# A change to a kernel

A Trainium2 kernel in raw Bass. Each change is traced through the code before it is run; then its result is given, and at the end why.

## The inputs

From the reference program:

~~~python
D_MODEL = 1024
BATCH = 1
SEQ = 512
DEPTH = 1
GRID_W = 64
CTX_LEN = 256
D_MIX = D_MODEL
ML_HEADS = 4
ML_HEAD_DIM = 128
ML_WIDTH = ML_HEADS * ML_HEAD_DIM
HG_HEADS = 4
HG_HEAD_DIM = 128
HG_WIDTH = HG_HEADS * HG_HEAD_DIM
ML_COLS = 4 * ML_WIDTH + 4 * ML_HEADS
HG_COLS = 5 * HG_WIDTH
IN_COLS = ML_COLS + HG_COLS
CONV_W = 3
D_FF = 2816
ML_CHUNK = 64
HG_CHUNK = 32
N_MOD = 6
EPS = 1e-6
F32 = jnp.float32
DEPTH_2 = 2
SB_HEADS = 4
SB_HEAD_DIM = 64
Q_BLOCK = 128
RET_HEADS = 4
RET_QK_DIM = 64
RET_V_DIM = 128
RET_CHUNK = 128
ROPE_BASE = 10000.0
POOL_GROUPS = 4
POOL_GROUP_DIM = 64
POOL_WINDOWS = (2, 4, 8, 16)
N_BRANCHES = 3
SB_W = SB_HEADS * SB_HEAD_DIM
RET_QK_W = RET_HEADS * RET_QK_DIM
RET_V_W = RET_HEADS * RET_V_DIM
POOL_W = POOL_GROUPS * POOL_GROUP_DIM
SPLITS = (SB_W, SB_W, SB_W, RET_QK_W, RET_QK_W, RET_V_W, RET_V_W, POOL_W, N_BRANCHES * D_MODEL)
D_IN = SB_W * 3 + RET_QK_W * 2 + RET_V_W * 2 + POOL_W + N_BRANCHES * D_MODEL
def setup_inputs(seed=0):
    out = dict(first_inputs(seed))
    for name, value in second_inputs(seed + 1).items():
        if name != "x":
            out[name + "_2"] = value
    return out
def setup_inputs(seed=0):
    import zlib
    import numpy as np
    out = dict(_drawn_inputs(seed))
    spreads = {}
    factors = {'mlstm_norm_w': 3.033,
     'hgrn_lb_logits': 8.0,
     'g_ffn1_2': 4.332,
     'pool_scale_2': 23.045,
     'g_ffn2_2': 38.364,
     'g_final_2': 22.72,
     'g_mix_2': 4.499}
    for name, (base, spread) in spreads.items():
        noise = np.random.default_rng([zlib.crc32(name.encode()), seed]).standard_normal(out[name].shape)
        drawn = base * np.exp(spread * noise) if base else spread * noise
        out[name] = __import__('jax').numpy.asarray(drawn.astype(out[name].dtype))
    for name, factor in factors.items():
        out[name] = (out[name] * factor).astype(out[name].dtype)
    return out
~~~

## The kernel

This version passes the check below. Parts that the changes do not touch are left out, as marked.

~~~python
from contextlib import ExitStack
import concourse.bass as bass
import numpy as np
from concourse import mybir
F32 = mybir.dt.float32
F32R = mybir.dt.float32r
U8 = mybir.dt.uint8
ALU = mybir.AluOpType
ACT = mybir.ActivationFunctionType
P = 128
D = 1024
KD = D // P
T = 512
# ... lines 14 to 17 left out
SLAB = 256
SB_HEADS, SB_DIM = 4, 64
RET_HEADS, RET_DIM = 4, 64
TT = T // P
# ... lines 22 to 29 left out
CT = 256
CTT = CT // P
TA = T + CT
TAT = TA // P
GRID = (T // 64, 64)
ML_HEADS, HG_HEADS = 4, 4
HEAD_DIM = 128
HEAD_SCALE = HEAD_DIM ** -0.5
ML_W = ML_HEADS * HEAD_DIM
HG_AT = 4 * ML_W + 4 * ML_HEADS
N_MOD = 6
MOD_TILES = N_MOD * KD
MOD_W = 2 * D
# ... lines 43 to 48 stand in the diff
       + [(n, HG_AT + o + e) for n, o in (("hq", 0), ("zf", ML_W), ("zb", 2 * ML_W), ("hv", 3 * ML_W), ("hg", 4 * ML_W)) for e in (0, SLAB)])
MV_AT, GATE_AT, MO_AT, CONV_SLABS = (1, 8), 2, (5, 9), (0, 4, 6, 7)
IN1_SLABS = len(IN1)
OUT1_SLABS = D // SLAB
# ... lines 53 to 63 left out
for i_, (name_, _) in enumerate(IN1):
# ... lines 65 to 90 left out
LATC = (slice(CT, TA), slice(0, T))
# ... lines 92 to 97 left out
def build(nc, io):
    with ExitStack() as ctx:
        base = [(nc.sbuf_base + 63) // 64 * 64]
        def place(name, shape, dt, at=None):
            size = int(np.prod(shape[1:])) * (1 if dt == U8 else 4)
            if at is None:
                at = base[0]
                base[0] = (at + size + 63) // 64 * 64
            return nc.alloc_sbuf_tensor_at(name, shape, dt, offset=at)
        def sem(name):
            return ctx.enter_context(nc.semaphore(name))
# ... lines 109 to 112 left out
        raw = [place(f"raw{b}", [P, 8, SLAB], F32) for b in range(2)]
# ... lines 114 to 116 left out
        TILE = 4 * T
        modraw = [place(f"modraw{k}", [P, MOD_W], F32, arena + (12 + 4 * k) * TILE if k < 7 else raw_at - 8 * TILE) for k in range(KD)]
# ... lines 119 to 126 left out
        ident = place("ident", [P, P], F32)
# ... lines 128 to 142 left out
        gcol = place("gcol", [P, 2, TAT, ML_HEADS], F32)
        VW = HEAD_DIM + 1
        nought = place("nought", [1, 2 * VW], mybir.dt.bfloat16, pad_at + 4416)
        emt = place("emt", [P, 2, TT, ML_HEADS], F32)
        def tile_at(name, shape, n, dt=F32):
            return place(name, shape, dt, int(arena + n * TILE))
        ch = tile_at("ch", [P, KD, CT], 0, F32R)
        cl = tile_at("cl", [P, KD, CT], 4, F32R)
        cx = tile_at("cx", [P, KD, CT], 8)
        modrow = [place("modrow0", [P, MOD_W // 4], F32, raw_at - 4 * TILE), place("modrow1", [P, MOD_W // 4], F32, int(raw_at - 2.25 * TILE))]
        mq = tile_at("mq", [P, ML_HEADS, T], 8)
# ... lines 154 to 164 stand in the diff
        mlraw = place("mlraw", [P, 2, TT, VW], F32, pad_at)
        ysum = place("ysum", [P, TT, HEAD_DIM], F32, scratch + 4 * TILE)
        ysq = place("ysq", [P, TT, HEAD_DIM], F32, scratch + 5 * TILE)
        den = place("den", [P, 2, TT], F32, pad_at + 4160)
# ... lines 169 to 171 left out
        cacc = [place(f"cacc{t}", [P, TA], F32, scratch + 2 * t * TILE) for t in range(2)]
# ... lines 173 to 175 left out
        hv = tile_at("hv", [P, TAT, ML_W], 12)
        hz = [tile_at(f"hz{d}", [P, HG_HEADS, TA], 18 + 6 * d) for d in range(2)]
        hg = tile_at("hg", [P, HG_HEADS, T], 0)
        hf = [place("hf0", [P, HG_HEADS, TA], F32, scratch), tile_at("hf1", [P, HG_HEADS, TA], 30)]
        resetm = place("resetm", [P, TA], F32, pad_at)
        ptmp = tile_at("ptmp", [P, TA], 5.5)
        pend = place("pend", [P, 2, HG_HEADS, TAT], F32, pad_at + 2 * TILE)
        epend = place("epend", [P, 2, HG_HEADS, TAT], F32, pad_at + 2 * TILE + 256)
# ... lines 184 to 220 left out
        sp_ = tile_at("sp", [P, LIVE_ALL], 27)
# ... lines 222 to 254 left out
        pm = [ctx.enter_context(nc.psum_tensor(f"pm{b}", [P, 2, T], F32)) for b in range(2)]
        pa = [ctx.enter_context(nc.psum_tensor(f"pa{b}", [P, T], F32)) for b in range(4)]
        raw_loaded = [sem("raw_loaded0"), sem("raw_loaded1")]
# ... lines 258 to 264 left out
        x_loaded, ctx_loaded = sem("x_loaded"), sem("ctx_loaded")
        mod_row, mod_turned = sem("mod_row"), sem("mod_turned")
        mod_loaded, mod_used, mod_in, mod_done, lb_step, lb_exp = (
# ... lines 268 to 271 left out
        gates_copied, gact, gstep, gtr, gcol_done = (
            sem("gates_copied"), sem("gact"), sem("gstep"), sem("gtr"), sem("gcol_done"))
        mb_ready, mb_copied, ms_ready, w_pre, w_exp, w_rest, a_made, nd_acc = (
            sem("mb_ready"), sem("mb_copied"), sem("ms_ready"), sem("w_pre"), sem("w_exp"), sem("w_rest"), sem("a_made"), sem("nd_acc"))
        ml_den, ml_scaled, ml_sum, ml_sq, ml_ss, ml_rstd, ml_unit, ml_turned, ml_h = (
# ... lines 277 to 308 left out
        def cols(name, at, n=1):
# ... lines 310 to 340 left out
        def conv_channels(c):
            name, at = IN1[CONV_SLABS[c]]
            return at // P
        def mod_turned_to(n):
            tiles = slice(MOD_TILES1 * n, MOD_TILES1 * n + MOD_TILES1)
            bias = cols("b_mod", MOD_TILES1 * n, MOD_TILES1).rearrange("p (g t o) -> p t g o", g=4, o=1).to_broadcast([P, 4, 4, 2])
# ... lines 347 to 374 left out
        def slab_view(w, l, c0):
            return w[l].rearrange("(k p) n -> p k n", p=P)[:, :, c0:c0 + SLAB] if isinstance(c0, int) else \
                w[l].rearrange("(k p) n -> p k n", p=P)[:, :, bass.ds(c0, SLAB)]
        block = ctx.enter_context(nc.Block())
        @block.sync
        def _(sp):
            def down_loads(s1, w):
                with sp.Fori(0, KD // 2) as j:
                    for b in range(2):
                        for i in range(2):
                            sp.wait_ge(split_done, s1 + 2 * b + i - 1 + 4 * j)
                            sp.sem_inc(stick, 1)
                            sp.dma_start(raw[i][:].rearrange("p k n -> p (k n)")[:, 0:DOWN_K * P].rearrange("p (k n) -> p k n", n=P),
                                         w[b][:, :, bass.ds(2 * P * j + P * i, P)]).then_inc(raw_loaded[i], 16)
# ... lines 389 to 400 stand in the diff
                if i >= 2:
                    sp.wait_ge(split_done, 2 + i - 1)
                if name == "gate":
                    sp.dma_start(raw[i % 2][:].rearrange("p k n -> p (k n)")[:, 0:KD // 2 * P], io["w_gate"][c0]).then_inc(raw_loaded[i % 2], 16)
                else:
                    sp.dma_start(raw[i % 2][:], slab_view(io["w_in"], 0, c0)).then_inc(raw_loaded[i % 2], 16)
            for i in range(KD, MOD_LOADS):
# ... lines 408 to 411 left out
                sp.dma_start(raw[i % 2][:].rearrange("p k n -> p (k n)"), wm[i % KD][:, MOD_W * (i // KD):MOD_W * (i // KD) + MOD_W]).then_inc(mod_loaded[i % 2], 16)
            for i in range(OUT1_SLABS):
# ... lines 414 to 417 left out
                sp.dma_start(raw[i % 2][:], slab_view(io["w_out"], 0, SLAB * i)).then_inc(raw_loaded[i % 2], 16)
            with sp.Fori(0, UP_STEPS) as j:
                for b in range(2):
                    sp.wait_ge(split_done, UP1_AT + b - 1 + 2 * j)
                    sp.sem_inc(stick, 1)
                    sp.dma_start(raw[b][:], slab_view(io["w_up"], 0, FF * b + SLAB * j)).then_inc(raw_loaded[b], 16)
            down1 = io["w_down"][0].rearrange("(h k p) n -> h p k n", p=P, h=2)
            for n in range(2 * KD):
                i, b, g = n % 4, n // 4 % 2, n // 8
                sp.wait_ge(split_done, DOWN1_AT + n - 1)
                sp.dma_start(raw[n % 2][:].rearrange("p k n -> p (k n)")[:, 0:DOWN_K * P].rearrange("p (k n) -> p k n", n=P),
                             down1[b][:, :, P * (4 * g + i):P * (4 * g + i) + P]).then_inc(raw_loaded[n % 2], 16)
            def ffn(l, f):
                w1, w3, w2 = (io[f"{n}_ffn{f + 1}_2"] for n in ("w1", "w3", "w2"))
                s0 = ffn_slab(l, f)
                with sp.Fori(0, UP_STEPS) as j:
                    for b, w in ((0, w1), (1, w3)):
                        sp.wait_ge(split_done, s0 + b - 1 + 2 * j)
                        sp.sem_inc(stick, 1)
                        sp.dma_start(raw[b][:], slab_view(w, l, SLAB * j)).then_inc(raw_loaded[b], 16)
# ... lines 438 to 440 left out
            def mix(l):
# ... lines 442 to 445 left out
                for i, c0 in enumerate(order):
                    sp.wait_ge(split_done, s0 + i - 1)
                    sp.dma_start(raw[i % 2][:], slab_view(win, l, c0)).then_inc(raw_loaded[i % 2], 16)
                with sp.Fori(0, 4) as j:
                    for g in range(3):
                        sp.wait_ge(split_done, s0 + 10 + g - 1 + 4 * j)
                        sp.sem_inc(stick, 1)
                        sp.dma_start(raw[g % 2][:], slab_view(win, l, COL["gate"] + g * D + SLAB * j)).then_inc(raw_loaded[g % 2], 16)
                    sp.wait_ge(split_done, s0 + 13 - 1 + 4 * j)
                    sp.sem_inc(stick, 1)
                    for k0, n, name in ((0, 2, "sb"), (2, 4, "ret"), (6, 2, "pool")):
                        sp.dma_start(raw[1][:, k0:k0 + n, :], slab_view(io[f"w_branch_{name}_2"], l, SLAB * j)).then_inc(raw_loaded[1], 16)
                with sp.Fori(0, 2) as j:
                    for b in range(2):
                        sp.wait_ge(split_done, s0 + 26 + b - 1 + 2 * j)
                        sp.sem_inc(stick, 1)
                        sp.dma_start(raw[b][:], slab_view(io["w_out_2"], l, SLAB * (2 * j + b))).then_inc(raw_loaded[b], 16)
# ... lines 463 to 480 left out
        def _(pool):
# ... lines 482 to 486 left out
            def split(idx, b, loaded, n=8 * SLAB):
                pool.wait_ge(raw_loaded[b], 16 * loaded)
# ... lines 489 to 562 left out
            def hidden_low(q, j):
                pool.wait_ge(hidden_done, 2 + 2 * j)
                pool.sem_inc(tick, 1)
                at = slice(2 * j, 2 * j + 2) if isinstance(j, int) else bass.ds(2 * j, 2)
# ... lines 567 to 600 left out
        def act_high(k, gain):
            at = bass.ds(k, 1)
# ... lines 603 to 613 left out
        def act_root(act, n, W=T, rstd=rstd):
            nc.scalar.preload_act_table_set("natural_log_exp_and_others")
            act.wait_ge(sq_summed, n + 1)
            nc.scalar.activation(rstd[:, 0:W], pa[0][:, 0:W], ACT.Ln, bias=eps[:], scale=1.0 / D).then_inc(std_done, 1)
            act.wait_ge(std_done, n + 1)
            nc.scalar.activation(rstd[:, 0:W], rstd[:, 0:W], ACT.Exp, scale=-0.5).then_inc(rstd_done, 1)
        @block.scalar
        def _(act):
# ... lines 622 to 625 left out
            nc.scalar.activation(lbe[:], lbe[:], ACT.Exp).then_inc(lb_exp, 1)
# ... lines 627 to 629 left out
            def head_root(h, bank):
                act.wait_ge(t_ss, h + 1)
                nc.scalar.activation(head_sq(h), bank, ACT.Ln, bias=eps[:], scale=1.0 / HEAD_DIM).then_inc(t_std, 1)
                act.wait_ge(t_std, 2 * h + 1)
                nc.scalar.activation(bank, head_sq(h), ACT.Exp, scale=-0.5).then_inc(t_std, 1)
            def head_high(h):
                act.wait_ge(t_step, h + 1)
                nc.scalar.activation(yh_h[:, h, 0:T], hq[:, h, :], ACT.Copy).then_inc(t_hi, 1)
            def first():
                nc.scalar.preload_act_table_set("natural_log_exp_and_others")
                for n, (src, loaded, w) in enumerate(((x, x_loaded, T), (cx, ctx_loaded, CT))):
# ... lines 641 to 643 left out
                    nc.scalar.activation(std[:, 0:w], pa[n][:, 0:w], ACT.Ln, bias=eps[:], scale=1.0 / D).then_inc(std_done, 1)
                    act.wait_ge(std_done, n + 1)
                    nc.scalar.activation(pa[n][:, 0:w], std[:, 0:w], ACT.Exp, scale=-0.5).then_inc(rstd_done, 1)
# ... lines 647 to 649 left out
                nc.scalar.activation(modrow[0][:], pm[1][:, 0, :], ACT.Copy).then_inc(mod_row, 1)
                act.wait_ge(mod_done, 1)
                for n, (hi, w) in enumerate(((hh, T), (ch, CT))):
                    for k in range(KD):
                        act.wait_ge(hn_done, 8 * n + k + 1)
                        nc.scalar.activation(hi[:, k, :], pa[2 + k % 2][:, 0:w], ACT.Identity, bias=mod_col(0, k, n)).then_inc(hh_done, 1)
                def tokens(i, lat, ctx_):
                    p = IN1_P[i]
                    act.wait_ge(slab_used, 2 + i + 1)
                    nc.scalar.activation(lat, pm[p][:].rearrange("p a (b c) -> p (a b) c", b=2), ACT.Copy).then_inc(pm_free[p], 1)
                    nc.scalar.activation(ctx_, pa[p][:].rearrange("p (b c) -> p b c", b=2), ACT.Copy).then_inc(ctx_free[p], 1)
                def values(i, e):
# ... lines 662 to 664 left out
                    nc.scalar.activation(mv[:, 0:TT, hs, 0:HEAD_DIM], pm[p][:].rearrange("p a (b h c) -> p (a b) h c", b=2, h=2), ACT.Copy).then_inc(
                        pm_free[p], 1)
                    nc.scalar.activation(mv[:, TT:TAT, hs, 0:HEAD_DIM], pa[p][:].rearrange("p (b h c) -> p b h c", b=2, h=2), ACT.Copy).then_inc(
                        ctx_free[p], 1)
                def centre(c):
# ... lines 670 to 674 left out
                    for t, ctx_ in ((0, False), (0, True), (1, True), (1, False)) if is_k else ((0, False), (1, False)):
                        src, dst = (pa[p][:, CT * t:CT * t + CT], cacc[t][:, T:TA]) if ctx_ else (pm[p][:, t, :], cacc[t][:, 0:T])
                        nc.scalar.activation(dst, src, ACT.Copy, scale=cols("ml_conv", 8 * 4 + conv_channels(c) + t)).then_inc(ml_centre, 1)
# ... lines 678 to 693 left out
                for g in range(4):
                    d, rows = g // 2, slice(32 * g, 32 * g + 4)
                    dst = (GI, GF)[g % 2][d]
                    gb = col[0:4, COL_AT["gate_b"] + g:COL_AT["gate_b"] + g + 1]
                    nc.scalar.activation(dst[:, LATC[d]], pm[g_p][rows, 0, :], ACT.Identity, bias=gb).then_inc(gates_copied, 1)
                    nc.scalar.activation(dst[:, CTXC[d]], pa[g_p][rows, 0:CT], ACT.Identity, bias=gb).then_inc(gates_copied, 1)
                nc.scalar.preload_act_table_set("natural_log_exp_and_others")
                act.wait_ge(gates_copied, 8)
# ... lines 702 to 723 stand in the diff
                nc.scalar.preload_act_table_set("natural_log_exp_and_others")
                def maxima(h):
                    for d in range(2):
                        act.wait_ge(mb_ready, 2 * h + d + 1)
# ... lines 728 to 731 left out
                        nc.scalar.activation(nmb[h % 2][d][:], pa[2 + d][:], ACT.Copy).then_inc(mb_copied, 1)
                def weights(h, i):
                    s = TAT * h + i
                    for d in range(2):
                        r, w, n = 2 * s + d, wt[d][s % 2], nmb[h % 2][d]
                        act.wait_ge(mb_copied, 2 * h + d + 1)
                        if s >= 2:
                            act.wait_ge(a_made, r - 3)
                        if i < 2:
                            nc.scalar.activation(w[:], n[:], ACT.Exp, scale=-1.0, bias=gcol[:, d, TT + i, h:h + 1]).then_inc(w_exp, 1)
# ... lines 742 to 744 left out
                        if c.stop > c.start:
                            nc.scalar.activation(w[:, c], n[:, c], ACT.Exp, scale=-1.0, bias=gcol[:, d, j, h:h + 1]).then_inc(w_rest, 1)
                        act.wait_ge(w_pre, 8 * h + 2 * j + d + 1)
                        nc.scalar.activation(w[:, dg], w[:, dg], ACT.Exp, scale=-1.0).then_inc(w_exp, 1)
                def taken(h):
                    for d in range(2):
# ... lines 751 to 753 left out
                        nc.scalar.activation(mlraw[:, d].rearrange("p (a b) c -> p a (b c)", b=2), pm[d][:, :, 0:2 * VW], ACT.Copy).then_inc(pm_free[d], 1)
                def scaled(h):
# ... lines 756 to 758 left out
                    for t in range(TT):
                        nc.scalar.activation(ysum[:, t, :], mlraw[:, 0, t, 0:HEAD_DIM], ACT.Copy, scale=rec[:, 0, t:t + 1]).then_inc(ml_scaled, 1)
# ... lines 761 to 765 left out
                def rooted(h):
                    act.wait_ge(ml_ss, h + 1)
                    if h:
                        act.wait_ge(ml_unit, h)
# ... lines 770 to 776 stand in the diff
                        weights(h, i)
                        if h == 0 and i == 0:
                            values(MV_AT[1], 1)
                        if h == 0 and i == 1:
# ... lines 781 to 784 left out
                        if i == 4 and h + 1 < ML_HEADS:
                            maxima(h + 1)
                for step in (taken, scaled, squared, rooted):
                    step(ML_HEADS - 1)
                act.wait_ge(t_done, 1)
                def log_forget(d):
                    act.wait_ge(hg_step, 2 + 19 * d + 8)
                    nc.scalar.activation(hf[d][:], hf[d][:], ACT.Ln).then_inc(hg_ln, 1)
                for i in range(10, IN1_SLABS):
                    name, e, p = IN1[i][0], i % 2, IN1_P[i]
# ... lines 795 to 805 left out
                    else:
# ... lines 807 to 812 left out
                        nc.scalar.activation(hz[d][:, two, 0:T], z, ACT.Sigmoid, scale=-1.0).then_inc(pm_free[p], 1)
                        nc.scalar.activation(hf[d][:, two, T:TA], zc, ACT.Sigmoid).then_inc(hg_sig, 1)
                        act.wait_ge(hg_sig, n + 2)
                        nc.scalar.activation(hz[d][:, two, T:TA], zc, ACT.Sigmoid, scale=-1.0).then_inc(ctx_free[p], 1)
                act.dma_start(hgmask[:], io["c_hgmask"]).then_inc(hgmask_loaded, 16)
# ... lines 818 to 822 left out
                nc.scalar.activation(epend[:], pend[:], ACT.Exp).then_inc(hep_done, 1)
                def decay_in(n):
# ... lines 825 to 827 left out
                    nc.scalar.activation(ea[:], hf[d][:, h, :], ACT.Exp).then_inc(ea_made, 1)
# ... lines 829 to 836 left out
                def mod_rest(r):
# ... lines 838 to 840 left out
                    nc.scalar.activation(modrow[1][:], pm[0][:, 1, :], ACT.Copy).then_inc(mod_row, 1)
                def keys_tok(n):
# ... lines 843 to 845 left out
                    nc.scalar.activation(ktok[:, 0:4, :], pa[2][:].rearrange("p (c k) -> p c k", k=P), ACT.Copy).then_inc(ht_copied, 1)
                    act.wait_ge(ht_ready, 2 * n + 2)
                    nc.scalar.activation(ktok[:, 4, :], pa[3][:, 0:P], ACT.Copy).then_inc(ht_copied, 1)
# ... lines 849 to 851 left out
                for n in range(LEVELS * HG_HEADS):
# ... lines 853 to 859 left out
                    nc.scalar.activation(e[0][:, :, low], y[0][:, :, low], ACT.Exp, scale=-1.0).then_inc(hx_exp, 1)
                    act.wait_ge(hy_done, 2 * n + 2)
                    nc.scalar.activation(e[0][:, :, up], y[1][:, :, up], ACT.Exp).then_inc(hx_exp, 1)
# ... lines 863 to 1071 left out
        def dve_square(v, n, i, done, start=False, W=T):
# ... lines 1073 to 1076 left out
            else:
                v.wait_ge(sq_added, done - 1)
                nc.vector.tensor_tensor(acc, acc, sq[i][:, 0:W], ALU.add).then_inc(sq_added, 1)
        def dve_low(v, n, k, gain):
            v.wait_ge(hh_done, 8 * (n - 1) + 1 + k)
            at = bass.ds(k, 1)
            nc.vector.scalar_tensor_tensor(hl[:, at, :], x[:, at, :], col[:, bass.ds(gain + k, 1)], hh[:, at, :].bitcast(F32),
                                           ALU.mult, ALU.subtract).then_inc(hl_done, 1)
        def dve_down(v, n, s1, add, low=None):
# ... lines 1086 to 1105 left out
        def _(v):
# ... lines 1107 to 1109 left out
            def lower_bounds():
# ... lines 1111 to 1113 left out
                for i in range(2):
                    nc.vector.tensor_tensor(lbe[:, :, i, :], lg[:, :, i, :], lbm[:], ALU.subtract).then_inc(lb_step, 1)
                v.wait_ge(lb_exp, 1)
                nc.vector.tensor_tensor(lbm[:], lbe[:, :, 0, :], lbe[:, :, 1, :], ALU.add).then_inc(lb_step, 1)
# ... lines 1118 to 1129 left out
            def mlstm():
                def conv(c):
                    i, c0, n0 = CONV_SLABS[c], CONV_AT[c], CENTRE_AT[c]
                    p, is_k = IN1_P[i], IN1[i][0] == "mk"
                    for e, tap in enumerate(t_ for t_ in range(9) if t_ != 4):
                        for t in range(2):
                            src, at = tap_views(image(pm[p][:, t, :]), tap)
# ... lines 1137 to 1141 left out
                            nc.vector.scalar_tensor_tensor(dst, src, cols("ml_conv", 8 * tap + conv_channels(c) + t), dst, ALU.mult, ALU.add).then_inc(conv_step, 1)
                    v.wait_ge(conv_step, c0 + 16)
                    v.sem_inc(pm_free[p], 1)
                    if is_k:
                        for e, tap in enumerate((3, 5)):
                            a, b = (slice(0, CT - 1), slice(1, CT)) if e == 0 else (slice(1, CT), slice(0, CT - 1))
                            for t in range(2):
                                src, dst = pa[p][:, CT * t:CT * t + CT][:, a], cacc[t][:, T:TA][:, b]
                                if e:
                                    v.wait_ge(conv_step, c0 + 16 + 2 * e + t - 1)
                                nc.vector.scalar_tensor_tensor(dst, src, cols("ml_conv", 8 * tap + conv_channels(c) + t), dst, ALU.mult, ALU.add).then_inc(conv_step, 1)
# ... lines 1153 to 1155 left out
                conv(1)
                nc.vector.memset(nought[:], 0.0).then_inc(nought_made, 1)
                for d in range(2):
                    b = 6 * d
# ... lines 1160 to 1180 stand in the diff
                        return
                    dg = slice(P * j, P * j + P)
                    for d in range(2):
                        v.wait_ge(mb_copied, 2 * h + d + 1)
                        v.wait_ge(a_made, 2 * s + d - 3)
                        nc.vector.scalar_tensor_tensor(wt[d][s % 2][:, dg], nmb[h % 2][d][:, dg], gcol[:, d, j, h:h + 1], mlmask[:, d, :],
                                                       ALU.subtract, ALU.max).then_inc(w_pre, 1)
                def denominator(h):
# ... lines 1189 to 1195 left out
                    nc.vector.tensor_tensor(den[:], den[:], emt[:, :, :, h], ALU.max).then_inc(ml_den, 1)
                    v.wait_ge(ml_den, 3 * h + 2)
                    nc.vector.reciprocal(rec[:], den[:]).then_inc(ml_den, 1)
                def both(h):
                    for t in range(TT):
                        v.wait_ge(ml_scaled, TT * h + t + 1)
                        nc.vector.scalar_tensor_tensor(ysum[:, t, :], mlraw[:, 1, t, 0:HEAD_DIM], rec[:, 1, t:t + 1], ysum[:, t, :], ALU.mult, ALU.add).then_inc(
                            ml_sum, 1)
                def sums(h):
# ... lines 1205 to 1207 left out
                    nc.vector.tensor_reduce(yss[:], ysq[:], mybir.AxisListType.X, ALU.add).then_inc(ml_ss, 1)
# ... lines 1209 to 1212 left out
                def gated_head(h):
                    v.wait_ge(ml_turned, h + 1)
                    nc.vector.scalar_tensor_tensor(mq[:, h, :], pa[2][:], cols("ml_norm", h), mo[:, h, :], ALU.mult, ALU.mult).then_inc(ml_h, 1)
# ... lines 1216 to 1238 left out
                v.wait_ge(ml_h, ML_HEADS)
                nc.vector.tensor_copy(ym_h[:], mq[:]).then_inc(t_hi, 1)
                v.wait_ge(t_hi, 1)
                nc.vector.tensor_tensor(ym_l[:], mq[:], ym_h[:].bitcast(F32), ALU.subtract).then_inc(t_done, 1)
            def hgrn():
# ... lines 1244 to 1249 left out
                for d in range(2):
# ... lines 1251 to 1255 left out
                    for h in range(HG_HEADS):
                        nc.vector.tensor_scalar(hf[d][:, h, :], hf[d][:, h, :], om[:, d, h:h + 1], lb[:, d, h:h + 1], ALU.mult, ALU.add).then_inc(hg_step, 1)
# ... lines 1258 to 1261 left out
                    for h in range(HG_HEADS):
                        if d == 0:
                            nc.vector.tensor_tensor_scan(hf[0][:, h, :], resetm[:], hf[0][:, h, :], 0.0, ALU.mult, ALU.add).then_inc(hg_step, 1)
# ... lines 1265 to 1324 left out
                def mod_rest(r):
                    v.wait_ge(mod_turned, r + 2)
                    to, bias = mod_turned_to(r + 1)
# ... lines 1328 to 1355 left out
            def first():
                lower_bounds()
                v.wait_ge(mod_turned, 1)
                to, bias = mod_turned_to(0)
# ... lines 1360 to 1416 left out
                def up_conv(q, j):
                    for b in range(2):
                        c0 = CONV1 + 16 * b + 32 * j
                        for e, tap in enumerate(t_ for t_ in range(9) if t_ != 4):
                            for i in range(2):
                                src, at = tap_views(image(up_bank(q, b, i)), tap)
# ... lines 1423 to 1505 left out
            def mix(l):
# ... lines 1507 to 1515 left out
                rows = mrcol[:].rearrange("p (t o) -> p t o", o=1).to_broadcast([P, TT, SLAB])
# ... lines 1517 to 1713 left out
        def _(pe):
# ... lines 1715 to 1750 left out
            def turned(k):
# ... lines 1752 to 1869 left out
                        pe.wait_ge(hl_done, 2 * KD)
                        last = context_t(b, p, between)
                last.then_inc(slab_used, 1)
            def modulation(first_, end):
# ... lines 1874 to 1880 stand in the diff
                        src, out = raw[i % 2][:].rearrange("p k n -> p (k n)"), pm[0][:, 1, :]
                        if k == 0 and i > KD:
                            pe.wait_ge(mod_added, i // KD - 1)
                    for g in range(4):
# ... lines 1885 to 1887 left out
            def mod_turn(row, bank):
                which = ident[:].rearrange("p (g c) -> p g c", g=4)[:, :, 0:2]
# ... lines 1890 to 1894 left out
                nc.tensor.matmul(bank, ones[:], head_sq(h), start=True, stop=True).then_inc(t_ss, 1)
            def mlstm():
                def gate_columns(part):
                    if part != 1:
# ... lines 1899 to 1916 stand in the diff
                def scores(s):
                    h, i = s // TAT, s % TAT
                    if s >= 2:
                        pe.wait_ge(a_made, 2 * s - 2)
# ... lines 1921 to 1932 stand in the diff
                    if h:
                        pe.wait_ge(ml_h, h)
                    for t in range(TT):
# ... lines 1936 to 1942 stand in the diff
                        pe.wait_ge(conv_silu, 8)
                        pe.wait_ge(ctx_free[0], IN1_CTX[CONV_SLABS[3]] + 1)
                        scores(0)
# ... lines 1946 to 1950 left out
                for h in range(ML_HEADS):
                    for i in range(TAT):
                        s = TAT * h + i
                        if s + 1 < TAT * ML_HEADS:
# ... lines 1955 to 1975 left out
            def hgrn():
# ... lines 1977 to 2020 left out
                for n in range(LEVELS * HG_HEADS):
# ... lines 2022 to 2046 left out
                    for r, at in enumerate(MOD_AT):
                        if at <= n < at + KD:
                            next(rest)
                        if n == at + KD + 1:
# ... lines 2051 to 2053 left out
            def first():
# ... lines 2055 to 2057 left out
                        nc.tensor.matmul(pa[n][:, 0:w], ones[:], sq[k % 2][:, 0:w], start=k == 0, stop=k == KD - 1).then_inc(sq_added, 1)
                pe.sem_inc(sq_summed, 2)
                pe.wait_ge(mod_in, 1)
                for _ in modulation(0, KD):
# ... lines 2062 to 2067 stand in the diff
                for i in range(11, IN1_SLABS):
                    in1(i)
                hgrn()
                pe.wait_ge(t_done, 1)
# ... lines 2072 to 2275 left out
def constants():
    c = {}
    c["c_ident"] = np.eye(P, dtype=np.float32)
    j, i = np.meshgrid(np.arange(P), np.arange(P), indexing="xy")
    c["c_trineg"] = -(i >= j).astype(np.float32)
    c["c_onesneg"] = -np.ones((P, P), np.float32)
    c["c_dmask"] = (i >= j).astype(np.float32)
    f = np.float32
    half = RET_DIM // 2
    inv = f(10000.0) ** (-np.arange(half, dtype=f) / f(half))
    ang = np.arange(T, dtype=f)[:, None] * inv[None, :]
    cos, sin = np.cos(ang).T, np.sin(ang).T
    c["c_rope"] = np.ascontiguousarray(np.stack([np.tile(cos, (4, 1)), np.tile(np.concatenate([-sin, sin]), (2, 1))], 1).astype(f))
    lg = np.log(1.0 - 2.0 ** (-5.0 - np.arange(RET_HEADS, dtype=np.float64)))
# ... lines 2290 to 2296 stand in the diff
    win = np.repeat(np.array(POOL_WINDOWS), 64).reshape(2, P)
# ... lines 2298 to 2303 stand in the diff
    return np.ascontiguousarray(w.reshape(2, KD // 2, P, P).transpose(0, 2, 1, 3).reshape(2, P, KD // 2 * P))
def packed(g):
    gate = np.zeros((4, P), np.float32)
    for at in range(0, P, 32):
        gate[:, at:at + ML_HEADS] = g["mlstm_gate_b"][0].reshape(4, ML_HEADS)
    rows = [g["g_ffn1_2"], g["g_mix_2"], g["g_ffn2_2"], g["g_final_2"], g["pool_scale_2"], g["norm1_w"], g["norm2_w"], g["final_norm_w"],
            np.stack([g["c"][0].reshape(KD, P), g["c_ctx"].reshape(KD, P)], 1), g["mlstm_norm_w"], g["hgrn_norm_w"], g["hgrn_lb_logits"],
            g["b_mod"], g["mlstm_conv_w"], g["ffn_conv_w"], gate]
    return np.ascontiguousarray(np.concatenate([r.reshape(-1, P) for r in rows]).T)
def kernel(**inputs):
    import concourse.bacc as bacc
    from concourse.bass_utils import run_bass_kernel_spmd as run
    nc = bacc.Bacc("TRN2", target_bir_lowering=False, num_devices=1)
    arrays, io = {}, {}
# ... lines 2318 to 2325 stand in the diff
        io[name] = nc.dram_tensor("in_" + name, a.shape, mybir.dt.from_np(a.dtype), kind="ExternalInput").ap()
    io["out"] = nc.dram_tensor("out_0", (1, T, D), F32, kind="ExternalOutput").ap()
    build(nc, io)
    r = run(nc, [arrays], core_ids=[0])
    return r.results[0]["out_0"]
~~~

## The check

Each version is built for the chip and then run in the instruction-level simulator with its race detector on. The run must end, and the outputs must be finite and agree with the reference within bounds. A version can fail by a data race, a semaphore race, a deadlock, NaN or inf, wrong values, a read of memory that it has not written, or a refusal by the build. The simulator fills memory that was never written with NaN and refuses most reads of bytes that still belong to an earlier tile. The race detector takes semaphore waits and drains, with what follows from them, as order. Queue order serves between TensorE's matmuls and transposes, except in the row-tile case below; on another engine it does not order a compute instruction's write after an earlier compute instruction's read, whatever the distance. It also counts as data races, when nothing orders them, two engines on one PSUM bank and 32-partition quadrant, reads included; two matmuls from different row tiles of one tiling mode into one bank and quadrant; and two Pool instructions in which different Q7 cores both read or both write the same 16 partitions, the cores being counted from each operand's start partition. A wait on an engine's compute instruction covers its earlier compute instructions. Most reads of SBUF or PSUM bytes last written under another tensor's name are refused, padding included.

## Change 1, to the kernel above

~~~diff
--- before.py
+++ after.py
@@ -43,6 +43,7 @@
 MOD_PARTS = N_MOD * D // MOD_W
 MOD_TILES1 = 2 * KD
 MOD_LOADS = MOD_PARTS * KD
+MOD_GROUP = (0, 0, 1, 1, 2, 2, 2, 3)
 LEVELS = 7
 IN1 = ([("mq", 0), ("mv", 2 * ML_W), ("gate", 0), ("gate", 1), ("mq", SLAB), ("mo", 3 * ML_W), ("mk", ML_W),
         ("mk", ML_W + SLAB), ("mv", 2 * ML_W + SLAB), ("mo", 3 * ML_W + SLAB)]
@@ -154,11 +155,11 @@
         mk = tile_at("mk", [P, ML_HEADS, TA], 12)
         mv = tile_at("mv", [P, TAT, ML_HEADS, VW], 18)
         mo = tile_at("mo", [P, ML_HEADS, T], 24.0625)
-        GI = [tile_at(f"gi{d}", [4, TA], 28.0625 + 1.5 * d) for d in range(2)]
-        GF = [tile_at(f"gf{d}", [4, TA], 31.0625 + 1.5 * d) for d in range(2)]
-        GT = [tile_at(f"gt{d}", [4, TA], 34.0625 + 1.5 * d) for d in range(2)]
+        GI = [tile_at(f"gi{d}", [32 * d + 4, TA], 28.0625 + 1.5 * d)[32 * d:32 * d + 4] for d in range(2)]
+        GF = [tile_at(f"gf{d}", [32 * d + 4, TA], 31.0625 + 1.5 * d)[32 * d:32 * d + 4] for d in range(2)]
+        GT = [tile_at(f"gt{d}", [32 * d + 4, TA], 34.0625 + 1.5 * d)[32 * d:32 * d + 4] for d in range(2)]
         wt = [[tile_at(f"wt{d}{b}", [P, T], 37.0625 + 2 * d + b) for b in range(2)] for d in range(2)]
-        bsel = tile_at("bsel", [4, ML_HEADS, P], 41.0625)
+        bsel = tile_at("bsel", [36, ML_HEADS, P], 41.0625)
         mlmask = tile_at("mlmask", [P, 2, P], 42.0625)
         nmb = [[tile_at("nmb00", [P, T], 28.0625), tile_at("nmb01", [P, T], 29.0625)], [tile_at("nmb10", [P, T], 30.0625), tile_at("nmb11", [P, T], 34.0625)]]
         aw = [[place(f"aw{d}{b}", [P, T], F32, scratch + (2 * d + b) * TILE) for b in range(2)] for d in range(2)]
@@ -389,12 +390,12 @@
             sp.dma_start(ident[:], io["c_ident"]).then_inc(const_loaded, 16)
             for dst, name in ((col, "cols"), (bsel, "c_bsel"), (mlmask, "c_mlmask")):
                 sp.dma_start(dst[:], io[name]).then_inc(const_loaded, 16)
-            sp.dma_start(x[:], io["xT"].rearrange("(k p) t -> p k t", p=P)).then_inc(x_loaded, 16)
-            sp.dma_start(cx[:], io["ctxT"].rearrange("(k p) t -> p k t", p=P)).then_inc(ctx_loaded, 16)
-            sp.dma_start(raw[0][:], slab_view(io["w_in"], 0, IN1[0][1])).then_inc(raw_loaded[0], 16)
+            sp.dma_start(x[:].rearrange("p k t -> p (k t)"), io["xT"]).then_inc(x_loaded, 16)
+            sp.dma_start(cx[:].rearrange("p k t -> p (k t)"), io["ctxT"]).then_inc(ctx_loaded, 16)
+            sp.dma_start(raw[0][:].rearrange("p k n -> p (k n)"), io["w_first"]).then_inc(raw_loaded[0], 16)
             wm = io["w_mod"][0].rearrange("(k p) n -> k p n", p=P)
             for k in range(KD):
-                sp.dma_start(modraw[k][:], wm[k][:, 0:MOD_W]).then_inc(mod_loaded[k // 2], 16)
+                sp.dma_start(modraw[k][:], wm[k][:, 0:MOD_W]).then_inc(mod_loaded[MOD_GROUP[k]], 16)
             for i, (name, c0) in enumerate(IN1):
                 if i == 0:
                     continue
@@ -702,22 +703,21 @@
                 act.sem_inc(pm_free[g_p], 1)
                 act.sem_inc(ctx_free[g_p], 1)
                 for d in range(2):
-                    nc.scalar.activation(GT[d][:], GF[d][:], ACT.Abs).then_inc(gact, 1)
+                    nc.scalar.activation(GT[d], GF[d], ACT.Abs).then_inc(gact, 1)
                     act.wait_ge(gact, 3 * d + 1)
-                    nc.scalar.activation(GT[d][:], GT[d][:], ACT.Exp, scale=-1.0).then_inc(gact, 1)
+                    nc.scalar.activation(GT[d], GT[d], ACT.Exp, scale=-1.0).then_inc(gact, 1)
                     act.wait_ge(gact, 3 * d + 2)
-                    nc.scalar.activation(GT[d][:], GT[d][:], ACT.Ln, bias=1.0).then_inc(gact, 1)
+                    nc.scalar.activation(GT[d], GT[d], ACT.Ln, bias=1.0).then_inc(gact, 1)
                 centre(1)
                 conv_out(1)
                 output_gate(0)
                 centre(2)
                 nc.scalar.preload_act_table_set("natural_log_exp_and_others")
-                act.wait_ge(gtr, 1)
-                nc.scalar.activation(gcol[:], pa[2][:, 0:2 * TAT * ML_HEADS].rearrange("p (d t h) -> p d t h", d=2, h=ML_HEADS),
-                                     ACT.Copy).then_inc(gcol_done, 1)
-                act.wait_ge(gtr, 2)
-                nc.scalar.activation(emt[:], pa[3][:, 0:2 * TT * ML_HEADS].rearrange("p (d t h) -> p d t h", d=2, h=ML_HEADS),
-                                     ACT.Exp, scale=-1.0).then_inc(gcol_done, 1)
+                for d in range(2):
+                    act.wait_ge(gtr, d + 1)
+                    turned, ends = pa[2 + d][:, 0:TAT * ML_HEADS], pa[2 + d][:, TAT * ML_HEADS:(TAT + TT) * ML_HEADS]
+                    nc.scalar.activation(gcol[:, d], turned.rearrange("p (t h) -> p t h", h=ML_HEADS), ACT.Copy).then_inc(gcol_done, 1)
+                    nc.scalar.activation(emt[:, d], ends.rearrange("p (t h) -> p t h", h=ML_HEADS), ACT.Exp, scale=-1.0).then_inc(gcol_done, 1)
                 conv_out(2)
                 centre(3)
                 conv_out(3)
@@ -770,7 +770,7 @@
                     nc.scalar.activation(yrs[:], yss[:], ACT.Ln, bias=eps[:], scale=1.0 / HEAD_DIM).then_inc(ml_rstd, 1)
                     act.wait_ge(ml_rstd, 2 * h + 1)
                     nc.scalar.activation(yrs[:], yrs[:], ACT.Exp, scale=-0.5).then_inc(ml_rstd, 1)
-                act.wait_ge(gcol_done, 2)
+                act.wait_ge(gcol_done, 4)
                 maxima(0)
                 for h in range(ML_HEADS):
                     for i in range(TAT):
@@ -1160,21 +1160,21 @@
                     way = slice(None) if d == 0 else slice(None, None, -1)
                     v.wait_ge(gates_copied, 8)
                     v.wait_ge(gact, 3 * d + 3)
-                    nc.vector.scalar_tensor_tensor(GF[d][:], GF[d][:], 0.0, GT[d][:], ALU.min, ALU.subtract).then_inc(gstep, 1)
+                    nc.vector.scalar_tensor_tensor(GF[d], GF[d], 0.0, GT[d], ALU.min, ALU.subtract).then_inc(gstep, 1)
                     v.wait_ge(gstep, b + 1)
                     nc.vector.tensor_tensor_scan(GT[d][:, way], GF[d][:, way], GF[d][:, way], 0.0, ALU.add, ALU.min).then_inc(gstep, 1)
                     v.wait_ge(gstep, b + 2)
-                    nc.vector.tensor_tensor(GI[d][:], GI[d][:], GT[d][:], ALU.subtract).then_inc(gstep, 1)
+                    nc.vector.tensor_tensor(GI[d], GI[d], GT[d], ALU.subtract).then_inc(gstep, 1)
                     v.wait_ge(gstep, b + 3)
                     nc.vector.tensor_tensor_scan(GF[d][:, way], GI[d][:, way], GI[d][:, way], 0.0, ALU.max, ALU.max).then_inc(gstep, 1)
                     v.wait_ge(gstep, b + 4)
-                    nc.vector.tensor_tensor(GT[d][:], GT[d][:], GF[d][:], ALU.add).then_inc(gstep, 1)
+                    nc.vector.tensor_tensor(GT[d], GT[d], GF[d], ALU.add).then_inc(gstep, 1)
                     v.wait_ge(gstep, b + 5)
-                    nc.vector.tensor_scalar_max(GT[d][:], GT[d][:], -80.0).then_inc(gstep, 1)
+                    nc.vector.tensor_scalar_max(GT[d], GT[d], -80.0).then_inc(gstep, 1)
                 conv(2)
                 conv(3)
                 v.wait_ge(conv_silu, 8)
-                v.wait_ge(gcol_done, 2)
+                v.wait_ge(gcol_done, 4)
                 def pre(s):
                     h, j = s // TAT, s % TAT - 2
                     if j < 0:
@@ -1874,7 +1874,7 @@
                 for i in range(first_, end):
                     k = i % KD
                     if i < KD:
-                        pe.wait_ge(mod_loaded[k // 2], 32)
+                        pe.wait_ge(mod_loaded[MOD_GROUP[k]], 16 * MOD_GROUP.count(MOD_GROUP[k]))
                         src, out = modraw[k][:], pm[1][:, 0, :]
                     else:
                         pe.wait_ge(mod_loaded[i % 2], 16 * (3 + (i - KD) // 2))
@@ -1899,18 +1899,15 @@
                         return
                     pe.wait_ge(gates_copied, 8)
                     for d in range(2):
-                        pe.wait_ge(gstep, 6 * d + 3)
+                        rows = slice(32 * d, 32 * d + 4)
+                        pe.wait_ge(gstep, 6 * d + 6)
                         for t in range(TAT):
                             at = LATC[d].start + P * t if t < TT else CTXC[d].start + P * (t - TT)
-                            o = (d * TAT + t) * ML_HEADS
-                            last = nc.tensor.transpose(pa[2][:, o:o + ML_HEADS], GI[d][:, at:at + P], ident[0:4, 0:4])
-                    last.then_inc(gtr, 1)
-                    for d in range(2):
-                        pe.wait_ge(gstep, 6 * d + 6)
+                            nc.tensor.transpose(pa[2 + d][:, ML_HEADS * t:ML_HEADS * t + ML_HEADS], GI[d][:, at:at + P], ident[rows, rows])
                         for t in range(TT):
-                            o = (d * TT + t) * ML_HEADS
-                            last = nc.tensor.transpose(pa[3][:, o:o + ML_HEADS], GT[d][:, LATC[d].start + P * t:LATC[d].start + P * t + P], ident[0:4, 0:4])
-                    last.then_inc(gtr, 1)
+                            o = (TAT + t) * ML_HEADS
+                            last = nc.tensor.transpose(pa[2 + d][:, o:o + ML_HEADS], GT[d][:, LATC[d].start + P * t:LATC[d].start + P * t + P], ident[rows, rows])
+                        last.then_inc(gtr, 1)
                 for i in range(4, 7):
                     in1(i)
                 in1(7, gate_columns)
@@ -1921,12 +1918,12 @@
                     at = T + P * i if i < 2 else P * (i - 2)
                     nc.tensor.matmul(pa[s % 2][:], mk[:, h, at:at + P], mq[:, h, :], start=True, stop=True).then_inc(ms_ready, 1)
                 def maxima(h):
+                    if h >= 1:
+                        pe.wait_ge(mb_copied, 2 * h)
+                    if h >= 3:
+                        pe.wait_ge(ml_h, h - 2)
                     for d in range(2):
-                        if h >= 1:
-                            pe.wait_ge(mb_copied, 2 * h + d - 1)
-                        if h >= 3:
-                            pe.wait_ge(ml_h, h - 2)
-                        nc.tensor.matmul(pa[2 + d][:], bsel[:, h, :], GF[d][:, LATC[d]], start=True, stop=True).then_inc(mb_ready, 1)
+                        nc.tensor.matmul(pa[2 + d][:], bsel[32 * d:32 * d + 4, h, :], GF[d][:, LATC[d]], start=True, stop=True).then_inc(mb_ready, 1)
                 def turned(h):
                     pe.wait_ge(ml_unit, h + 1)
                     pe.wait_ge(mb_copied, 2 * min(h + 2, ML_HEADS - 1) + 1)
@@ -1936,7 +1933,7 @@
                         last = nc.tensor.transpose(pa[2][:, P * t:P * t + P], ysum[:, t, :], ident[:])
                     last.then_inc(ml_turned, 1)
                 def first_maxima():
-                    pe.wait_ge(gcol_done, 2)
+                    pe.wait_ge(gcol_done, 4)
                     maxima(0)
                 def first_scores(part):
                     if part == 0:
@@ -2062,6 +2059,8 @@
                     pass
                 pe.wait_ge(mod_row, 1)
                 mod_turn(modrow[0], pm[1][:, 1, :])
+                for _ in range(8):
+                    nc.tensor.matmul(pm[0][:, 0, 0:P], ident[:], ident[:], start=True, stop=True)
                 for i in range(4):
                     in1(i)
                 mlstm()
@@ -2290,7 +2289,9 @@
     diff = (np.arange(T)[None, :] - np.arange(P)[:, None]).astype(np.float64)
     dec = np.where(diff[:, None, :] >= 0, np.exp(np.maximum(diff, 0)[:, None, :] * lg[None, :, None]), 0.0)
     c["c_decay"] = np.ascontiguousarray(dec.astype(f))
-    c["c_bsel"] = np.ascontiguousarray(np.repeat(np.eye(ML_HEADS, dtype=f)[:, :, None], P, 2))
+    c["c_bsel"] = np.zeros((36, ML_HEADS, P), f)
+    for at in (0, 32):
+        c["c_bsel"][at:at + ML_HEADS] = np.eye(ML_HEADS, dtype=f)[:, :, None]
     c["c_mlmask"] = np.ascontiguousarray(np.where(np.stack([(i <= j), (i >= j)], 1), 0.0, 1e30).astype(f))
     levels = [(i >> (m + 1) == j >> (m + 1)) & (i >> m != j >> m) for m in range(LEVELS)]
     c["c_hgmask"] = np.ascontiguousarray(np.stack(levels, 1).astype(f))
@@ -2298,6 +2299,8 @@
     cnt = np.minimum(np.arange(PAD)[None, None, :] + 1, win.T[:, :, None])
     c["c_invcnt"] = np.ascontiguousarray((1.0 / cnt).astype(f))
     return c
+def by_partition(a):
+    return np.ascontiguousarray(a.reshape(-1, P, a.shape[1]).transpose(1, 0, 2).reshape(P, -1))
 def gate_slabs(g):
     w = np.zeros((D, 4, 32), np.float32)
     w[:, :, 0:ML_HEADS] = g["w_in"][0][:, 4 * ML_W:HG_AT].reshape(D, 4, ML_HEADS)
@@ -2318,8 +2321,9 @@
     given = {k: np.ascontiguousarray(v) for k, v in inputs.items()}
     given["cols"] = packed(given)
     given["w_gate"] = gate_slabs(given)
-    given["xT"] = np.ascontiguousarray(given.pop("x")[0].T)
-    given["ctxT"] = np.ascontiguousarray(given.pop("ctx")[0].T)
+    given["w_first"] = by_partition(given["w_in"][0][:, 0:SLAB])
+    given["xT"] = by_partition(given.pop("x")[0].T)
+    given["ctxT"] = by_partition(given.pop("ctx")[0].T)
     given.update(constants())
     for name, a in given.items():
         arrays["in_" + name] = a
~~~

### Trace

1. The diff in order.
- `MOD_GROUP` is new and maps eight modraw loads to mod_loaded semaphores.
- GI, GF, GT for d=1 move to partitions 32..35, at unchanged byte offsets. bsel grows to 36 rows.
- SP loads x, cx and raw[0] from host-permuted arrays. The modraw loads increment `mod_loaded[MOD_GROUP[k]]`.
- ACT drops `[:]` on the gate tiles and reads gcol and emt per direction from pa[2+d]. gcol_done now reaches 4.
- DVE has the same six gate operations on slices, and waits for gcol_done 4.
- PE regroups modulation waits. It transposes gates into pa[2+d] from row 32d, hoists the waits in maxima, and gains eight matmuls into pm[0].
- The host has new c_bsel, `by_partition`, `w_first`, xT and ctxT.

2. Do the modulation counts agree? The loads for k=0..7 go to groups 0,0,1,1,2,2,2,3, so the totals are 32, 32, 48, 16. PE waits `16 * MOD_GROUP.count(...)`: k=0 waits 32 on group 0, k=4 waits 48 on group 2, and k=7 waits 16 on group 3. Each wait is for the full total of its group, so no partial fill from a neighbouring DMA can satisfy it. Later loads use `mod_loaded[i % 2]` with `16 * (3 + (i - KD) // 2)`: i=8 needs 48 on semaphore 0, which held 32. Groups 0 and 1 still hold 32, so that base is unchanged.

3. Do the permuted loads put the same values in place? `by_partition` on a (1024,512) array reshapes to (8,128,512), transposes to (128,8,512) and flattens to (128,4096). Element (p, k·512+t) is row k·128+p, column t. The destination `x[:].rearrange("p k t -> p (k t)")` is [128,4096] with the same order. cx gives (128,2048). w_first gives (128,2048) from columns 0:256 of w_in, and IN1[0] is ("mq", 0), so the slab is right. The arrays enter `given` before the loop that creates the io entries, so the name exists. Any other use of io["xT"] would be in left-out lines.

4. Do the wider tiles hit other storage? `place` sizes from `shape[1:]`, so a [36, TA] tile has the same 3072 bytes per partition as before. GI0 is at 28.0625..29.5625 tiles, GI1 ..31.0625, GF0 ..32.5625, GF1 ..34.0625, GT0 ..35.5625, GT1 ..37.0625. bsel stays 4·128·4 = 2048 bytes, ending at 42.0625 where mlmask starts. Its DMA writes all 36 rows from the (36,4,128) constant, so rows 32..35 are written under that name.

5. Who writes GI, GF and GT at partitions 32..35 before they are read? The ACT loop g=2,3 gives d=1, and `dst[:, LATC[d]]` plus `dst[:, CTXC[d]]` fill the slice. LATC[1] is 0:512; CTXC is left out, but it filled the remaining columns under the same indexing. GT[1] is written by Abs first. The source is at rows 64 and 96 of pm, the output at 32, the bias at 0. These are 4-lane operands starting on multiples of 32, and sources at 32g already differed from outputs at 0. In DVE the two SBUF inputs of each operation, such as GF[1] and GT[1], both start in quadrant 1, so the different-quadrant hang described in the Trainium skill's VectorE page does not arise.

6. Can PE read gates too early? DVE adds six to gstep per direction. For d=0 PE waits 6: GI was final at 3, GF at 4, GT at 6. For d=1 it waits 12. DVE's d=1 work waits only on gates_copied, gact and gstep, none of which needs gtr, so there is no cycle.

7. The transposes: `GI[1][:, at:at+P]` is [4,128] at partition 32, with `ident[32:36, 32:36]`, a 4×4 identity on the same partitions. The output is [128,4]. For d=0, t=0..5 fill columns 0..23 of pa[2], then GT t=0..3 fill 24..39. ACT reads 0:24 as (6,4) and 24:40 as (4,4), matching `gcol[:, d]` and `emt[:, d]`. gtr is incremented inside the d loop on the last transpose, giving 1 then 2.

8. Do two row tiles meet in one bank? Row tile 0 writes only pa[2] and row tile 32 only pa[3], both in gate_columns and in maxima (`bsel[32*d:32*d+4, h, :]` with GF[d]). Full-height transposes in `turned` use K=128, another tiling mode, and go to pa[2] after the mb_copied wait. ACT reads pa[2] after gtr 1 while PE may be writing pa[3], a different bank.

9. Could mb_ready or gtr be met by the wrong row tile's increment? ACT's wait for mb_ready 2h+1 expects d=0's matmul, and d=1's matmul may overlap it. The Trainium skill's TensorE page states that concurrent tile matmuls start and end in program order, so d=0 increments first. For gtr, PE additionally waits gstep 12 between the two. This is the thinnest point, since the check treats data order across row tiles specially, but its stated rule that a wait on an engine's compute instruction covers its earlier compute instructions points the same way.

10. The hoisted waits in maxima: h=0 is guarded by `gcol_done, 4`, which follows all four ACT reads. h=1 waits mb_copied 2, h=2 waits 4, h=3 waits 6 and ml_h 1. The old code's d=1 trip already waited 2h. For h=3, ml_h 1 comes from `turned(0)`, which needs mb_copied 5, supplied by maxima(2). No circular dependence appears.

11. Old gcol_done thresholds: ACT, DVE, first_maxima all use 4 now. ACT's four increments follow both gtr waits. The nmb tiles overlap GI and GT0 bytes, but ACT writes them only after mb_ready, which PE reaches after every gate transpose. GF is not overlapped by nmb00 (28.0625), nmb01, nmb10 (to 31.0625) or nmb11 (34.0625).

12. The added matmuls write pm[0] bank 0, columns 0:128, with fp32 ident operands of shape [128,128]. ident was just read by mod_turn on the same engine. Is anyone using that bank? The printed startup work uses pa[0], pa[1], pa[2+k%2], pm[1][:,0] and pm[1][:,1]; pm[0] has its first consumer after in1. The next writes to it come from PE in queue order at full height.

13. Weighing: no certain fault was found. The riskiest new access is the pair of row-tiled matmuls in maxima and gate_columns, closed by `pa[2 + d]`, one bank per row tile, plus program-order completion for the shared semaphore. The dummy matmuls into pm[0] come next. The forecast is that the version passes.

Verdict before the run: it passes the check (chance of passing: 83 in 100).

### Result

The version passed the check. It also gave the right result on a Trainium2 chip.

## Why change 1 passed

A near version failed with a data race:

~~~text
PsumBankConflict: PSUM bank conflict (core 0): PE WRITE(pa2) and the earlier PE WRITE(pa2) both use PSUM bank 6, partitions 0-31, and nothing orders them: the earlier instruction is PE instruction #546 and engine PE is only synchronized with PE instructions through #396. PSUM collision: two Tensor Engine matmuls from different row tiles (stationary operands at SBUF partitions 0 and 32, tiling mode 32x128) write the same PSUM bank quadrant (partitions 0-127 and 0-127) without ordering. The PE array runs different row tiles of one tiling mode concurrently; on trn2 this is NRT error 1004 (PSUM_COLLISION) at 4 or more fp32 columns per matmul and silently wrong sums at 1-2 columns.
[cut]
~~~

From that version to this one (the hunks that bear on the fault; 3 others are left out):

~~~diff
--- before.py
+++ after.py
@@ -714,10 +714,9 @@
                 centre(2)
                 nc.scalar.preload_act_table_set("natural_log_exp_and_others")
-                act.wait_ge(gtr, 1)
-                nc.scalar.activation(gcol[:], pa[2][:, 0:2 * TAT * ML_HEADS].rearrange("p (d t h) -> p d t h", d=2, h=ML_HEADS),
-                                     ACT.Copy).then_inc(gcol_done, 1)
-                act.wait_ge(gtr, 2)
-                nc.scalar.activation(emt[:], pa[3][:, 0:2 * TT * ML_HEADS].rearrange("p (d t h) -> p d t h", d=2, h=ML_HEADS),
-                                     ACT.Exp, scale=-1.0).then_inc(gcol_done, 1)
+                for d in range(2):
+                    act.wait_ge(gtr, d + 1)
+                    turned, ends = pa[2 + d][:, 0:TAT * ML_HEADS], pa[2 + d][:, TAT * ML_HEADS:(TAT + TT) * ML_HEADS]
+                    nc.scalar.activation(gcol[:, d], turned.rearrange("p (t h) -> p t h", h=ML_HEADS), ACT.Copy).then_inc(gcol_done, 1)
+                    nc.scalar.activation(emt[:, d], ends.rearrange("p (t h) -> p t h", h=ML_HEADS), ACT.Exp, scale=-1.0).then_inc(gcol_done, 1)
                 conv_out(2)
                 centre(3)
@@ -1901,17 +1900,13 @@
                     pe.wait_ge(gates_copied, 8)
                     for d in range(2):
-                        pe.wait_ge(gstep, 6 * d + 3)
+                        rows = slice(32 * d, 32 * d + 4)
+                        pe.wait_ge(gstep, 6 * d + 6)
                         for t in range(TAT):
                             at = LATC[d].start + P * t if t < TT else CTXC[d].start + P * (t - TT)
-                            o = (d * TAT + t) * ML_HEADS
-                            last = nc.tensor.transpose(pa[2][:, o:o + ML_HEADS], GI[d][:, at:at + P], ident[32 * d:32 * d + 4, 32 * d:32 * d + 4])
-                    last.then_inc(gtr, 1)
-                    for d in range(2):
-                        pe.wait_ge(gstep, 6 * d + 6)
+                            nc.tensor.transpose(pa[2 + d][:, ML_HEADS * t:ML_HEADS * t + ML_HEADS], GI[d][:, at:at + P], ident[rows, rows])
                         for t in range(TT):
-                            o = (d * TT + t) * ML_HEADS
-                            last = nc.tensor.transpose(pa[3][:, o:o + ML_HEADS], GT[d][:, LATC[d].start + P * t:LATC[d].start + P * t + P],
-                                                       ident[32 * d:32 * d + 4, 32 * d:32 * d + 4])
-                    last.then_inc(gtr, 1)
+                            o = (TAT + t) * ML_HEADS
+                            last = nc.tensor.transpose(pa[2 + d][:, o:o + ML_HEADS], GT[d][:, LATC[d].start + P * t:LATC[d].start + P * t + P], ident[rows, rows])
+                        last.then_inc(gtr, 1)
                 for i in range(4, 7):
                     in1(i)
~~~

The easiest place to break is `gate_columns`. Moving `GI[1]` and `GT[1]` to partition 32 makes the d=1 transposes a different row tile from d=0. The rule is in the message and in the Trainium skill's PSUM page: two TensorE writes from different row tiles of one tiling mode into one bank and quadrant collide, and queue order does not separate them.

The near version used the same moved tiles but wrote both directions to one bank: `pa[2][:, o:o + ML_HEADS]` with `o = (d * TAT + t) * ML_HEADS`. Columns 24 to 47 of d=1 followed columns 0 to 23 of d=0. The intervening `pe.wait_ge(gstep, 6 * d + 3)` waits for DVE, not for the earlier transposes. The message names two PE writes of pa2 from partitions 0 and 32, with PE synchronized only through #396 against #546. Likely the pair is a d=0 and a d=1 gate transpose. Its pa[3] half mixed the tiles in the same way, not reported in the text shown.

The passing version writes `pa[2 + d]`, so each row tile has its own bank, and ACT reads `turned` and `ends` from that bank. `maxima` also uses `pa[2 + d]`. The kernel before the change shared pa[2] safely, because all its gate tiles began at partition 0: one row tile, where queue order serves.

The trace in hindsight. The forecast was right. Step 8 decided it: row tile 0 writes only pa[2], row tile 32 only pa[3], in both `gate_columns` and `maxima`. One sentence of step 11 is false as written: ACT's first two `gcol_done` increments follow only the wait for gtr 1, and the last two follow gtr 2. Its conclusion stands, because the count of 4 is reached only after both waits. Recounted: 24 + 16 = 40 columns per bank, gstep 6 and 12, gcol_done 4, mod_loaded totals 32, 32, 48, 16.

The pass settles for the checker step 9's doubt about mb_ready and gtr, which are incremented by both row tiles, and step 12's doubt about the eight matmuls into pm[0], which rested on left-out `in1` lines. Step 3 left other uses of io["xT"] open, and step 5 inferred CTXC; the pass closes both. The separate chip run gave the right result.

To carry over. When a change moves a matmul or transpose operand to another 32-partition start, list every PSUM bank and quadrant that the old and new row tiles write, and check that no two row tiles of one tiling mode share a bank and quadrant or that a real wait or an explicit drain after the earlier TensorE write stands between them.
